# A change to a kernel

A Trainium2 kernel in raw Bass. Each change is traced through the code before it is run; then its result is given, and at the end why.

## The inputs

From the reference program:

~~~python
D_MODEL = 1024
BATCH = 1
SEQ = 256
DEPTH = 2
N_MIXERS = 2
N_CONV_LAYERS = (DEPTH + 1) // 2
N_ATTN_LAYERS = DEPTH // 2
D_FF = 2816
CONV_WIDTH = 31
DIFF_HEAD_DIM = 64
N_DIFF_HEADS = D_MODEL // (2 * DIFF_HEAD_DIM)
Q_BLOCK = 128
EPS = 1e-6
kernel_name = "hybrid_conformer_conv_diff_attn_macaron"
_drawn_inputs = setup_inputs
def setup_inputs(seed: int = 0) -> dict:
    key = jax.random.key(seed)
    ks = jax.random.split(key, 24)
    D, F, W, H, d = D_MODEL, D_FF, CONV_WIDTH, N_DIFF_HEADS, DIFF_HEAD_DIM
    NC, NA = N_CONV_LAYERS, N_ATTN_LAYERS
    nrm = lambda k, shape, s: jax.random.normal(k, shape, jnp.float32) * s
    gain = lambda k, shape: 1.0 + nrm(k, shape, 0.02)
    return {
        "x": nrm(ks[0], (BATCH, SEQ, D), 1.0),
        "ffn_norm": gain(ks[1], (DEPTH, 2, D)),
        "ffn_w_in": nrm(ks[2], (DEPTH, 2, D, 2 * F), D ** -0.5),
        "ffn_w_out": nrm(ks[3], (DEPTH, 2, F, D), F ** -0.5),
        "mix_norm": gain(ks[4], (DEPTH, D)),
        "conv_w_in": nrm(ks[5], (NC, D, 2 * D), D ** -0.5),
        "conv_b_in": nrm(ks[6], (NC, 2 * D), 0.02),
        "conv_dw": nrm(ks[7], (NC, W, D), W ** -0.5),
        "conv_dw_b": nrm(ks[8], (NC, D), 0.02),
        "conv_ln_g": gain(ks[9], (NC, D)),
        "conv_ln_b": nrm(ks[10], (NC, D), 0.02),
        "conv_w_out": nrm(ks[11], (NC, D, D), D ** -0.5),
        "conv_b_out": nrm(ks[12], (NC, D), 0.02),
        "attn_w_qkv": nrm(ks[13], (NA, D, 3 * D), D ** -0.5),
        "attn_q_norm": gain(ks[14], (NA, d)),
        "attn_k_norm": gain(ks[15], (NA, d)),
        "attn_lq1": nrm(ks[16], (NA, d), 0.1),
        "attn_lk1": nrm(ks[17], (NA, d), 0.1),
        "attn_lq2": nrm(ks[18], (NA, d), 0.1),
        "attn_lk2": nrm(ks[19], (NA, d), 0.1),
        "attn_subln_g": gain(ks[20], (NA, 2 * d)),
        "attn_w_out": nrm(ks[21], (NA, D, D), D ** -0.5),
    }
def setup_inputs(seed=0):
    import zlib
    import numpy as np
    out = dict(_drawn_inputs(seed))
    spreads = {}
    factors = {'ffn_norm': 3.373,
     'mix_norm': 2.917,
     'conv_b_in': 3.73,
     'conv_ln_g': 3.484,
     'conv_ln_b': 3.742,
     'attn_q_norm': 7.459,
     'attn_k_norm': 7.827,
     'attn_subln_g': 6.488}
    for name, (base, spread) in spreads.items():
        noise = np.random.default_rng([zlib.crc32(name.encode()), seed]).standard_normal(out[name].shape)
        drawn = base * np.exp(spread * noise) if base else spread * noise
        out[name] = __import__('jax').numpy.asarray(drawn.astype(out[name].dtype))
    for name, factor in factors.items():
        out[name] = (out[name] * factor).astype(out[name].dtype)
    return out
~~~

## The kernel

This version passes the check below. Parts that the changes do not touch are left out, as marked.

~~~python
import math
from contextlib import ExitStack
import numpy as np
import concourse.bass as bass
from concourse import mybir
ALU = mybir.AluOpType
ACT = mybir.ActivationFunctionType
F32 = mybir.dt.float32
F32R = mybir.dt.float32r
AX_X = mybir.AxisListType.X
P = 128
D = 1024
T = 256
TT = T // P
KT = D // P
F = 2816
W = 31
PAD = W - 1
H = 8
DH = 64
EPS = 1e-6
DEPTH = 2
LAMBDA_INIT = 0.8 - 0.6 * math.exp(-0.3 * 1)
HUGE = 3e38
FAR = 1e36
CH = 256
FCH = F // CH
BANK = 512
UNIT = 2048
HALF = UNIT // 2
RAW = 3
RING = 6
AHEAD = 4
MIX = 7552
VK = 3
ROWS = W + 3
PC = 64
GROUPS = (D - VK * P) // PC
SHIFTS = 16
LAG = SHIFTS - 1
HALVES = 2 * GROUPS
HALF_COLS = SHIFTS * PC
DIAG_RING = 4
STAGES = [("ffn", 0, 0, FCH), ("conv", 0, 0, 2 * D // BANK), ("ffn", 0, 1, FCH),
          ("ffn", 1, 0, FCH), ("attn", 1, 0, 3 * D // BANK), ("ffn", 1, 1, FCH)]
SECOND = {"ffn": FCH, "conv": KT // 2, "attn": KT // 2}
UNIT0, CHUNK0, OUT0, FFN0 = [], [], [], []
_u = _c = _o = _f = 0
for _kind, _, _, _chunks in STAGES:
# ... lines 50 to 57 left out
UNITS = _u
CONV, ATTN = 1, 4
POWERS = [("turn", 0, 0), ("turn", 1, 0), ("ln", 0, 0), ("turn", 2, 0), ("turn", 3, 0), ("turn", 4, 0)] \
    + [("qk", m, t) for m in range(4) for t in range(TT)] \
    + [("out", g, t) for g in range(2) for t in range(TT)] + [("turn", 5, 0)]
POWER_AT = {key: n for n, key in enumerate(POWERS)}
GROUP = 4
QKV_CHUNKS = [0, 2, 4, 1, 3, 5]
Q_OR_K = [0, 1, 3, 4]
STEPS = H * TT
EARLY = 4
TAPS_DONE = [VK * W - EARLY - 2, VK * W - EARLY - 1, VK * W]
def trunk(nc, x, ffn_norm, mix_norm, conv_b_in, conv_b_out,
          attn_q_norm, attn_k_norm, attn_lq1, attn_lk1, attn_lq2, attn_lk2, attn_subln_g,
          shape_consts, conv_table, conv_diags, units, out):
    with ExitStack() as ctx:
        def sb(name, shape, dt=F32):
            return ctx.enter_context(nc.sbuf_tensor(name, shape, dt))
        def sem(name):
            return ctx.enter_context(nc.semaphore(name))
        raw = [sb(f"raw{i}", [P, UNIT]) for i in range(RAW)]
        w_hi = [sb(f"w_hi{i}", [P, UNIT], F32R) for i in range(RING)]
        w_lo = [sb(f"w_lo{i}", [P, UNIT], F32R) for i in range(RING)]
        xs = sb("xs", [P, TT, D])
        xg = sb("xg", [P, TT, D])
        gain = sb("gain", [P, 2, D])
        a_hi = sb("a_hi", [P, KT, T], F32R)
        a_lo = sb("a_lo", [P, KT, T], F32R)
        h_hi = sb("h_hi", [P, 2, 2, T], F32R)
        h_lo = sb("h_lo", [P, 2, 2, T], F32R)
        hs = sb("hs", [P, 2, TT, CH])
        hid, sil = hs[:, 0, :, :], hs[:, 1, :, :]
        consts = sb("consts", [P, P + 2 * P])
        ident = consts[:, 0:P]
        dist = consts[:, P:3 * P]
        ss = sb("ss", [P, 6, TT, 2])
        rstd = sb("rstd", [P, 6, TT])
        msq = sb("msq", [P, 6, TT])
# ... lines 96 to 99 left out
        acc = ctx.enter_context(nc.psum_tensor("acc", [P, 4, BANK], F32))
        pg = ctx.enter_context(nc.psum_tensor("pg", [P, 2, BANK], F32))
        pt = ctx.enter_context(nc.psum_tensor("pt", [P, 2, BANK], F32))
# ... lines 103 to 110 left out
        cv = mix[:, at:at + KT * T].rearrange("p (k n) -> p k n", k=KT)
# ... lines 112 to 127 left out
        at += 1
        assert at <= MIX
        b_in = xg
        at = 0
        qT = mix[:, at:at + H * T].rearrange("p (h n) -> p h n", h=H)
        at += H * T
        kT = mix[:, at:at + H * T].rearrange("p (h n) -> p h n", h=H)
# ... lines 135 to 159 left out
        raw_ready = [sem(f"raw_ready{i}") for i in range(RAW)]
        hi_done = sem("hi_done")
        lo_done = sem("lo_done")
        unit_begun = sem("unit_begun")
        x_loaded = [sem(f"x_loaded{t}") for t in range(TT)]
        consts_loaded = sem("consts_loaded")
        gain0_loaded = sem("gain0_loaded")
        gain_loaded = [sem("gain_loaded0"), sem("gain_loaded1")]
        x_ready = sem("x_ready")
        xg_ready = sem("xg_ready")
        turned = sem("turned")
        a_hi_done = sem("a_hi_done")
        a_lo_done = sem("a_lo_done")
# ... lines 173 to 178 left out
        chunk_out = sem("chunk_out")
        hid_turned = sem("hid_turned")
        h_hi_done = sem("h_hi_done")
# ... lines 182 to 225 left out
        block = ctx.enter_context(nc.Block())
        def sums(g):
            return acc[:, 2 + g % 2, 0:P]
        def by_parity(j):
            return (pg, pt)[j // 2][:, j % 2, :].rearrange("p (i n) -> p i n", i=2)
        @block.sync
        def _(sp):
            def load(n):
                if n >= RAW:
                    sp.wait_ge(lo_done, 2 * (n - RAW + 1))
                sp.dma_start(raw[n % RAW][:, :], units[n]).then_inc(raw_ready[n % RAW], 16)
            for t in range(TT):
                sp.dma_start(xs[:, t, :], x[0, t * P:(t + 1) * P, :]).then_inc(x_loaded[t], 16)
            for n in range(UNITS):
                load(n)
            for half in range(2):
                for t in range(TT):
                    sp.wait_ge(x_ready, 4 * 5 + 2 * half + t + 1)
                    sp.dma_start(out[0, t * P:(t + 1) * P, half * BANK:(half + 1) * BANK],
                                 xs[:, t, half * BANK:(half + 1) * BANK]).then_inc(out_stored, 16)
            sp.wait_ge(out_stored, 16 * 4)
        @block.gpsimd
        def _(pool):
            gains = [ffn_norm[0, 0], mix_norm[0], ffn_norm[0, 1], ffn_norm[1, 0], mix_norm[1], ffn_norm[1, 1]]
            def load_gain(n):
                pool.dma_start(gain[:, n % 2, :], gains[n].partition_broadcast(P)).then_inc(gain_loaded[n % 2], 16)
# ... lines 252 to 259 left out
            for n, (kind, a, t) in enumerate(POWERS):
# ... lines 261 to 268 left out
                pool.wait_ge(mean_done, n + 1)
                nc.gpsimd.tensor_tensor(dst, src, exponent[:, 0:src.shape[-1]], ALU.pow).then_inc(power_done, 1)
                if kind == "turn" and a == 0:
                    pool.wait_ge(hi_done, 2 * 8)
                    load_gain(1)
                    pool.dma_start(table, conv_table).then_inc(table_loaded, 16)
                    pool.dma_start(b_out, conv_b_out[0].partition_broadcast(P)).then_inc(b_out_loaded, 16)
                if kind == "turn" and a < 4:
                    pool.wait_ge(xg_ready, 4 * (a + 1))
                    load_gain(a + 2)
                if kind == "turn" and a == 0:
                    for h in range(DIAG_RING):
# ... lines 281 to 295 left out
        def _(pe):
            def unit_ready(n, i=0):
                pe.wait_ge(lo_done, 2 * (n + 1) + i * 2 * RING)
# ... lines 299 to 307 left out
                    if ends is not None:
                        mm.then_inc(ends, 1)
            def first_unit(n, part, banks, hooks={}, i=0, norm=None):
                if n:
                    unit_ready(n, i)
                else:
                    pe.wait_ge(lo_done, 1)
                hi, lo = w_hi[n % RING], w_lo[n % RING]
                pieces = [(k, t) for k in range(4) for t in range(TT)]
                if norm is not None:
                    pieces.sort(key=lambda piece: piece[1])
                for j, (k, t) in enumerate(pieces):
                    if j in hooks:
                        hooks[j]()
                    if norm is not None and k == 0:
                        pe.wait_ge(a_lo_done, 4 * norm + 2 * part + t + 1)
                    if n == 0 and j == 2:
                        unit_ready(n)
                    kt = 4 * part + k
                    cols = slice(k * BANK, (k + 1) * BANK)
                    tok = slice(t * P, (t + 1) * P)
                    end = kt == KT - 1
                    products([banks[t]], a_hi[:, kt, tok], a_lo[:, kt, tok], [(hi[:, cols], lo[:, cols])],
                             kt == 0, end, j == 0, chunk_done if end else None)
            def second_unit(s, n, left, first, last, hooks={}, i=0, by_tile=False):
                unit_ready(n, i)
                hi, lo = w_hi[n % RING], w_lo[n % RING]
                def part(k, t, halves, end, begins):
                    s_hi, s_lo = left(k)
                    tok = slice(t * P, (t + 1) * P)
                    moves = [(hi[:, k * D + h * BANK:k * D + (h + 1) * BANK],
                              lo[:, k * D + h * BANK:k * D + (h + 1) * BANK]) for h in halves]
                    products([acc[:, 2 * t + h, :] for h in halves], s_hi[:, tok], s_lo[:, tok], moves,
                             first and k == 0, end, begins, acc_done if end else None)
                if last:
                    for h in range(2):
                        for t in range(TT):
                            if h == t == 1 and s + 1 < len(STAGES):
                                turn(s + 1, 0, 0)
                            for k in range(2):
                                part(k, t, (h,), k == 1, h == t == k == 0)
                else:
                    pieces = [(k, t) for k in range(2) for t in range(TT)]
                    if by_tile:
                        pieces.sort(key=lambda piece: piece[1])
                    for j, (k, t) in enumerate(pieces):
                        if j in hooks:
                            hooks[j]()
                        part(k, t, (0, 1), False, j == 0)
            def turn(r, half, t):
                pe.wait_ge(xg_ready, 4 * r + 2 * half + t + 1)
                if half:
                    pe.wait_ge(a_lo_done, 4 * r + t + 1)
                for k in range(4):
                    mm = pe.transpose(pt[:, t, k * P:(k + 1) * P],
                                      xg[:, t, half * BANK + k * P:half * BANK + (k + 1) * P], ident)
                mm.then_inc(turned, 1)
            def enter(s, banks):
                turn(s, 0, 1)
                first_unit(UNIT0[s], 0, banks, {5: lambda: turn(s, 1, 0), 6: lambda: turn(s, 1, 1)}, norm=s)
                first_unit(UNIT0[s] + 1, 1, banks, norm=s)
            def ffn(s):
                f, u, o0 = FFN0[s], UNIT0[s], OUT0[s]
                banks = [pg[:, t, :] for t in range(TT)]
                banks0 = [acc[:, 2 * t, :] for t in range(TT)]
                def turn_hidden(c, i=0):
                    pe.wait_ge(chunk_out, 2 * (o0 + c + 1) + i * 4)
                    for k in range(2):
                        for t in range(TT):
                            mm = pe.transpose(pt[:, 0, (2 * k + t) * P:(2 * k + t + 1) * P],
                                              hid[:, t, k * P:(k + 1) * P], ident)
                    mm.then_inc(hid_turned, 1)
                def hidden_ready(c, i=0):
                    pe.wait_ge(h_lo_done, FCH * f + c + 1 + i * 2)
                def left(slot):
                    return lambda k: (h_hi[:, slot, k, :], h_lo[:, slot, k, :])
                enter(s, banks0)
                def chunk(c, b, i, first):
                    if c > 1:
                        pe.wait_ge(chunk_out, 2 * (o0 + c) + i * 4)
                    n = u + 2 + 3 * (c - 1)
                    first_unit(n, 0, banks, {4: lambda: turn_hidden(c - 1, 0)} if first else {}, i)
                    first_unit(n + 1, 1, banks, {}, i)
                    hidden_ready(c - 1, i)
                    second_unit(s, n + 2, left((c - 1) % 2), first, False, {2: lambda: turn_hidden(c, i)}, i)
                chunk(1, 1, 0, True)
                chunk(2, 0, 0, False)
                with pe.Fori(0, (FCH - 3) // 2) as i:
                    chunk(3, 1, i, False)
                    chunk(4, 0, i, False)
                hidden_ready(FCH - 1)
                second_unit(s, u + 32, left((FCH - 1) % 2), False, True)
            def a_left(w):
                return lambda k: (a_hi[:, 2 * w + k, :], a_lo[:, 2 * w + k, :])
# ... lines 402 to 478 left out
            def attn(s):
# ... lines 480 to 580 left out
                second_unit(s, u + 14, a_left(2), False, False,
                            {1: lambda: turn_o(1, 1), 2: lambda: pe.wait_ge(o_lo_done, 4)}, by_tile=True)
                second_unit(s, u + 15, a_left(3), False, True)
            pe.wait_ge(consts_loaded, 16)
            turn(0, 0, 0)
            for s, (kind, _, _, _) in enumerate(STAGES):
                {"ffn": ffn, "conv": conv, "attn": attn}[kind](s)
        @block.scalar
        def _(act):
            def round_half(n, half, i=0):
                if half == 0:
                    act.wait_ge(raw_ready[n % RAW], 16 * (n // RAW + 1) + i * (16 * RING // RAW))
                    if n >= RING:
                        act.wait_ge(unit_begun, n - RING + 2 + i * RING)
                cols = slice(half * HALF, (half + 1) * HALF)
                nc.scalar.copy(w_hi[n % RING][:, cols], raw[n % RAW][:, cols]).then_inc(hi_done, 1)
            def tick(n, i=0, mid=None):
                if n + AHEAD < UNITS:
                    round_half(n + AHEAD, 0, i)
                if mid is not None:
                    mid()
                if n + AHEAD < UNITS:
                    round_half(n + AHEAD, 1, i)
            def turn(r, half, t):
                act.wait_ge(turned, 4 * r + 2 * half + t + 1)
                nc.scalar.copy(a_hi[:, 4 * half:4 * half + 4, t * P:(t + 1) * P],
                               pt[:, t, :].rearrange("p (k n) -> p k n", k=4)).then_inc(a_hi_done, 1)
            def square(r, half, t):
                if r == 0:
                    act.wait_ge(x_loaded[t], 16)
                else:
                    act.wait_ge(x_ready, 4 * (r - 1) + 2 * half + t + 1)
                if 4 * r + 2 * half + t >= 2:
                    act.wait_ge(ss_done, 4 * r + 2 * half + t - 1)
                nc.scalar.activation(junk[:, t, :], xs[:, t, half * BANK:(half + 1) * BANK], ACT.Square,
                                     accum_out=ss[:, r, t, half:half + 1]).then_inc(ss_done, 1)
            def enter(s):
                n = UNIT0[s] + AHEAD
                for half in range(2):
                    for t in range(TT):
                        turn(s, half, t)
                    for t in range(TT):
                        square(s, half, t)
                    round_half(n, half)
            def ffn(s):
                f, u, c0 = FFN0[s], UNIT0[s], CHUNK0[s]
                def gate(c, i=0):
                    for t in range(TT):
                        act.wait_ge(chunk_done, 2 * (c0 + c) + t + 1 + i * 4)
                        src = pg[:, t, 0:CH] if c else acc[:, 2 * t, 0:CH]
                        nc.scalar.activation(sil[:, t, :], src, ACT.Silu,
                                             scale=rstd[:, s, t:t + 1]).then_inc(silu_done, 1)
                def hidden(c, i=0):
                    act.wait_ge(hid_turned, FCH * f + c + 1 + i * 2)
                    nc.scalar.copy(h_hi[:, c % 2, :, :].rearrange("p k n -> p (k n)"), pt[:, 0, :]).then_inc(h_hi_done, 1)
                if s == 0:
                    for half in range(2):
                        for t in range(TT):
                            square(s, half, t)
                    for t in range(TT):
                        turn(s, 0, t)
                    for n in range(3):
                        round_half(n, 0)
                        round_half(n, 1)
                    for t in range(TT):
                        turn(s, 1, t)
                    round_half(3, 0)
                    round_half(3, 1)
                    tick(u)
                else:
                    enter(s)
                if s:
                    tick(u + 1)
                act.wait_ge(power_done, POWER_AT["turn", s, 0] + 1)
                gate(0)
                if s == 0:
                    tick(u + 1)
                tick(u + 2, 0, lambda: hidden(0))
                def chunk(c, i, skip_first):
                    n = u + 2 + 3 * (c - 1)
                    if not skip_first:
                        tick(n, i)
                    tick(n + 1, i)
                    gate(c, i)
                    tick(n + 2, i, lambda: hidden(c, i))
                chunk(1, 0, True)
                chunk(2, 0, False)
                peel = s == len(STAGES) - 1
                with act.Fori(0, (FCH - 3) // 2 - peel) as i:
                    chunk(3, i, False)
                    chunk(4, i, False)
                if peel:
                    chunk(FCH - 2, 0, False)
                    chunk(FCH - 1, 0, False)
                tick(u + 32)
            def conv(s):
                u, c0 = UNIT0[s], CHUNK0[s]
# ... lines 678 to 731 left out
            def attn(s):
# ... lines 733 to 757 left out
                def set_bias(h):
                    if h >= 2:
                        act.wait_ge(mx_done, 2 * h - 2)
                    nc.scalar.activation(bias[:, h % 2, :], dist, ACT.Copy, scale=-2.0 ** (-8.0 * (h + 1) / H)).then_inc(bias_set, 1)
# ... lines 762 to 797 left out
                tick(u + 1)
                act.wait_ge(lam_sum, 1)
                nc.scalar.activation(lsum, lsum, ACT.Exp).then_inc(lam_exp, 1)
                set_bias(0)
                set_bias(1)
                tick(u + 2)
                act.wait_ge(power_done, POWER_AT["turn", s, 0] + 1)
                take(0)
                tick(u + 3)
# ... lines 807 to 861 left out
                round_o(1, 1)
                tick(u + 14)
                tick(u + 15)
            act.dma_start(gain[:, 0, :], ffn_norm[0, 0].partition_broadcast(P)).then_inc(gain0_loaded, 16)
            act.dma_start(consts[:, :], shape_consts).then_inc(consts_loaded, 16)
            for s, (kind, _, _, _) in enumerate(STAGES):
                {"ffn": ffn, "conv": conv, "attn": attn}[kind](s)
        @block.vector
        def _(dve):
# ... lines 871 to 875 left out
            def power_ready(*key):
                dve.wait_ge(power_done, POWER_AT[key] + 1)
            def rest_half(n, half, i=0):
                dve.wait_ge(hi_done, 2 * n + half + 1 + i * 2 * RING)
                cols = slice(half * HALF, (half + 1) * HALF)
                nc.vector.tensor_tensor(w_lo[n % RING][:, cols], raw[n % RAW][:, cols],
                                        w_hi[n % RING][:, cols].bitcast(F32), ALU.subtract).then_inc(lo_done, 1)
            def tick(n, i=0, mid=None):
                if n + AHEAD < UNITS:
                    rest_half(n + AHEAD, 0, i)
                if mid is not None:
                    mid()
                if n + AHEAD < UNITS:
                    rest_half(n + AHEAD, 1, i)
            def update(r, half, t, scale):
                cols = slice(half * BANK, (half + 1) * BANK)
                dve.wait_ge(acc_done, 4 * (r - 1) + 2 * half + t + 1)
                nc.vector.scalar_tensor_tensor(out=xs[:, t, cols], in0=acc[:, 2 * t + half, :], scalar=scale,
                                               in1=xs[:, t, cols], op0=ALU.mult, op1=ALU.add).then_inc(x_ready, 1)
            def times_gain(r, half, t):
                cols = slice(half * BANK, (half + 1) * BANK)
                if r:
                    dve.wait_ge(x_ready, 4 * (r - 1) + 2 * half + t + 1)
                    dve.wait_ge(gain_loaded[r % 2], 16 * ((r + 1) // 2))
                else:
                    dve.wait_ge(x_loaded[t], 16)
                    dve.wait_ge(gain0_loaded, 16)
                nc.vector.tensor_tensor(xg[:, t, cols], xs[:, t, cols], gain[:, r % 2, cols], ALU.mult).then_inc(xg_ready, 1)
            def turn_rest(r, half, t):
                dve.wait_ge(a_hi_done, 4 * r + 2 * half + t + 1)
                dst = (slice(None), slice(4 * half, 4 * half + 4), slice(t * P, (t + 1) * P))
                nc.vector.tensor_tensor(a_lo[dst], pt[:, t, :].rearrange("p (k n) -> p k n", k=4),
                                        a_hi[dst].bitcast(F32), ALU.subtract).then_inc(a_lo_done, 1)
            def token_factors(r):
                dve.wait_ge(ss_done, 4 * (r + 1))
                link(nc.vector.tensor_tensor(msq[:, r, :], ss[:, r, :, 0], ss[:, r, :, 1], ALU.add))
                nc.vector.tensor_scalar(msq[:, r, :], msq[:, r, :], 1.0 / D, EPS, ALU.mult, ALU.add).then_inc(mean_done, 1)
            def enter(s, scale):
                if s == 0:
                    for half in range(2):
                        for t in range(TT):
                            times_gain(s, half, t)
                    for t in range(TT):
                        turn_rest(s, 0, t)
                    for n in range(3):
                        rest_half(n, 0)
                        rest_half(n, 1)
                    for t in range(TT):
                        turn_rest(s, 1, t)
                    token_factors(s)
                    rest_half(3, 0)
                    rest_half(3, 1)
# ... lines 928 to 940 left out
                token_factors(s)
                rest_half(n, 1)
            def ffn(s):
                f, u, c0 = FFN0[s], UNIT0[s], CHUNK0[s]
                def gated(c, i=0):
                    for t in range(TT):
                        dve.wait_ge(silu_done, 2 * (FCH * f + c) + t + 1 + i * 4)
                        src = pg[:, t, CH:2 * CH] if c else acc[:, 2 * t, CH:2 * CH]
                        nc.vector.scalar_tensor_tensor(out=hid[:, t, :], in0=src,
                                                       scalar=rstd[:, s, t:t + 1], in1=sil[:, t, :],
                                                       op0=ALU.mult, op1=ALU.mult).then_inc(chunk_out, 1)
                def hidden(c, i=0):
                    dve.wait_ge(h_hi_done, FCH * f + c + 1 + i * 2)
                    nc.vector.tensor_tensor(h_lo[:, c % 2, :, :].rearrange("p k n -> p (k n)"), pt[:, 0, :],
                                            h_hi[:, c % 2, :, :].rearrange("p k n -> p (k n)").bitcast(F32),
                                            ALU.subtract).then_inc(h_lo_done, 1)
                if s:
                    tick(u + 1)
                power_ready("turn", s, 0)
                gated(0)
                if s == 0:
                    tick(u + 1)
                tick(u + 2, 0, lambda: hidden(0))
                def chunk(c, i, skip_first):
                    n = u + 2 + 3 * (c - 1)
                    if not skip_first:
                        tick(n, i)
                    tick(n + 1, i)
                    gated(c, i)
                    tick(n + 2, i, lambda: hidden(c, i))
                chunk(1, 0, True)
                chunk(2, 0, False)
                peel = s == len(STAGES) - 1
                with dve.Fori(0, (FCH - 3) // 2 - peel) as i:
                    chunk(3, i, False)
                    chunk(4, i, False)
                if peel:
                    chunk(FCH - 2, 0, False)
                    chunk(FCH - 1, 0, False)
                tick(u + 32)
            def conv(s):
                u, c0 = UNIT0[s], CHUNK0[s]
# ... lines 983 to 1185 left out
NAMES = ["x", "ffn_norm", "mix_norm", "conv_b_in", "conv_b_out", "attn_q_norm", "attn_k_norm", "attn_lq1",
# ... lines 1187 to 1195 left out
    for s, (kind, layer, which, chunks) in enumerate(STAGES):
# ... lines 1197 to 1220 left out
def kernel(**inputs):
# ... lines 1222 to 1224 left out
    arrays, args = {}, []
    for name in NAMES:
        a = np.ascontiguousarray(inputs[name])
        arrays[f"in_{name}"] = a
        args.append(nc.dram_tensor(f"in_{name}", a.shape, mybir.dt.from_np(a.dtype), kind="ExternalInput").ap())
    away = np.arange(P)[:, None] + P - np.arange(2 * P)[None, :]
    consts = np.concatenate([np.eye(P), np.where(away < 0, FAR, away)], axis=1).astype(np.float32)
    arrays["in_consts"] = consts
    args.append(nc.dram_tensor("in_consts", consts.shape, F32, kind="ExternalInput").ap())
    table, spread = conv_layouts(*(np.asarray(inputs[n])[0] for n in ("conv_dw", "conv_dw_b", "conv_ln_g", "conv_ln_b")))
    for name, a in (("in_conv_table", table), ("in_conv_diags", spread)):
        arrays[name] = a
        args.append(nc.dram_tensor(name, a.shape, mybir.dt.from_np(a.dtype), kind="ExternalInput").ap())
# ... lines 1238 to 1240 left out
    args.append(nc.dram_tensor("in_units", a.shape, F32, kind="ExternalInput").ap())
    y = nc.dram_tensor("out_y", (1, T, D), F32, kind="ExternalOutput").ap()
# ... lines 1243 to 1245 left out
~~~

## The check

Each version is built for the chip and then run in the instruction-level simulator with its race detector on. The run must end, and the outputs must be finite and agree with the reference within bounds. A version can fail by a data race, a semaphore race, a deadlock, NaN or inf, wrong values, a read of memory that it has not written, or a refusal by the build. The simulator fills memory that was never written with NaN and refuses most reads of bytes that still belong to an earlier tile. The race detector takes semaphore waits and drains, with what follows from them, as order. Queue order serves between TensorE's matmuls and transposes, except in the row-tile case below; on another engine it does not order a compute instruction's write after an earlier compute instruction's read, whatever the distance. It also counts as data races, when nothing orders them, two engines on one PSUM bank and 32-partition quadrant, reads included; two matmuls from different row tiles of one tiling mode into one bank and quadrant; and two Pool instructions in which different Q7 cores both read or both write the same 16 partitions, the cores being counted from each operand's start partition. A wait on an engine's compute instruction covers its earlier compute instructions. Most reads of SBUF or PSUM bytes last written under another tensor's name are refused, padding included.

## Change 1, to the kernel above

~~~diff
--- before.py
+++ after.py
@@ -31,6 +31,8 @@
 RAW = 3
 RING = 6
 AHEAD = 4
+PIECED = 2
+WARM = (7, 4)
 MIX = 7552
 VK = 3
 ROWS = W + 3
@@ -69,7 +71,7 @@
 TAPS_DONE = [VK * W - EARLY - 2, VK * W - EARLY - 1, VK * W]
 def trunk(nc, x, ffn_norm, mix_norm, conv_b_in, conv_b_out,
           attn_q_norm, attn_k_norm, attn_lq1, attn_lk1, attn_lq2, attn_lk2, attn_subln_g,
-          shape_consts, conv_table, conv_diags, units, out):
+          shape_first, shape_dist, conv_table, conv_diags, units, out):
     with ExitStack() as ctx:
         def sb(name, shape, dt=F32):
             return ctx.enter_context(nc.sbuf_tensor(name, shape, dt))
@@ -87,9 +89,10 @@
         h_lo = sb("h_lo", [P, 2, 2, T], F32R)
         hs = sb("hs", [P, 2, TT, CH])
         hid, sil = hs[:, 0, :, :], hs[:, 1, :, :]
-        consts = sb("consts", [P, P + 2 * P])
-        ident = consts[:, 0:P]
-        dist = consts[:, P:3 * P]
+        first = sb("first", [P, P + KT])
+        ident = first[:, 0:P]
+        gain0 = first[:, P:P + KT]
+        dist = sb("dist", [P, 2 * P])[:, :]
         ss = sb("ss", [P, 6, TT, 2])
         rstd = sb("rstd", [P, 6, TT])
         msq = sb("msq", [P, 6, TT])
@@ -128,6 +131,7 @@
         at += 1
         assert at <= MIX
         b_in = xg
+        hT = cv[:, 0:2, :]
         at = 0
         qT = mix[:, at:at + H * T].rearrange("p (h n) -> p h n", h=H)
         at += H * T
@@ -161,9 +165,15 @@
         hi_done = sem("hi_done")
         lo_done = sem("lo_done")
         unit_begun = sem("unit_begun")
-        x_loaded = [sem(f"x_loaded{t}") for t in range(TT)]
-        consts_loaded = sem("consts_loaded")
-        gain0_loaded = sem("gain0_loaded")
+        x_loaded = [[sem(f"x_loaded{half}{t}") for t in range(TT)] for half in range(2)]
+        first_loaded = sem("first_loaded")
+        dist_loaded = sem("dist_loaded")
+        warm_set = sem("warm_set")
+        quarter_ready = [sem(f"quarter_ready{n}") for n in range(PIECED)]
+        even_hi_done = sem("even_hi_done")
+        even_lo_done = sem("even_lo_done")
+        tile_hi_done = sem("tile_hi_done")
+        tile_lo_done = sem("tile_lo_done")
         gain_loaded = [sem("gain_loaded0"), sem("gain_loaded1")]
         x_ready = sem("x_ready")
         xg_ready = sem("xg_ready")
@@ -234,9 +244,23 @@
                 if n >= RAW:
                     sp.wait_ge(lo_done, 2 * (n - RAW + 1))
                 sp.dma_start(raw[n % RAW][:, :], units[n]).then_inc(raw_ready[n % RAW], 16)
-            for t in range(TT):
-                sp.dma_start(xs[:, t, :], x[0, t * P:(t + 1) * P, :]).then_inc(x_loaded[t], 16)
-            for n in range(UNITS):
+            def load_quarter(n, k):
+                cols = slice(k * BANK, (k + 1) * BANK)
+                sp.dma_start(raw[n][:, cols], units[n][:, cols]).then_inc(quarter_ready[n], 16)
+            def load_x(half, t):
+                cols = slice(half * BANK, (half + 1) * BANK)
+                sp.dma_start(xs[:, t, cols], x[0, t * P:(t + 1) * P, cols]).then_inc(x_loaded[half][t], 16)
+            load_x(0, 0)
+            load_quarter(0, 0)
+            load_quarter(0, 1)
+            load_x(0, 1)
+            load_quarter(0, 2)
+            load_quarter(0, 3)
+            load_x(1, 0)
+            load_x(1, 1)
+            for k in range(4):
+                load_quarter(1, k)
+            for n in range(PIECED, UNITS):
                 load(n)
             for half in range(2):
                 for t in range(TT):
@@ -271,10 +295,12 @@
                 if kind == "turn" and a == 0:
                     pool.wait_ge(hi_done, 2 * 8)
                     load_gain(1)
+                    pool.dma_start(dist[:, :], shape_dist).then_inc(dist_loaded, 16)
                     pool.dma_start(table, conv_table).then_inc(table_loaded, 16)
                     pool.dma_start(b_out, conv_b_out[0].partition_broadcast(P)).then_inc(b_out_loaded, 16)
                 if kind == "turn" and a < 4:
-                    pool.wait_ge(xg_ready, 4 * (a + 1))
+                    if a:
+                        pool.wait_ge(xg_ready, 4 * a)
                     load_gain(a + 2)
                 if kind == "turn" and a == 0:
                     for h in range(DIAG_RING):
@@ -308,21 +334,30 @@
                     if ends is not None:
                         mm.then_inc(ends, 1)
             def first_unit(n, part, banks, hooks={}, i=0, norm=None):
-                if n:
+                early = norm == 0
+                if n >= 4:
                     unit_ready(n, i)
-                else:
-                    pe.wait_ge(lo_done, 1)
                 hi, lo = w_hi[n % RING], w_lo[n % RING]
                 pieces = [(k, t) for k in range(4) for t in range(TT)]
-                if norm is not None:
+                if early:
+                    pieces.sort(key=lambda piece: (piece[0] // 2, piece[1]))
+                elif norm is not None:
                     pieces.sort(key=lambda piece: piece[1])
                 for j, (k, t) in enumerate(pieces):
                     if j in hooks:
                         hooks[j]()
-                    if norm is not None and k == 0:
+                    if early:
+                        block = 2 * part + t
+                        if k == 3:
+                            pe.wait_ge(a_lo_done, block + 1)
+                        else:
+                            pe.wait_ge(tile_lo_done, 3 * block + k + 1)
+                    elif norm is not None and k == 0:
                         pe.wait_ge(a_lo_done, 4 * norm + 2 * part + t + 1)
-                    if n == 0 and j == 2:
-                        unit_ready(n)
+                    if early and k % 2 == 0:
+                        pe.wait_ge(even_lo_done, 2 * n + k // 2 + 1)
+                    elif n < 4:
+                        pe.wait_ge(lo_done, 2 * n + k // 2 + 1)
                     kt = 4 * part + k
                     cols = slice(k * BANK, (k + 1) * BANK)
                     tok = slice(t * P, (t + 1) * P)
@@ -355,14 +390,26 @@
                             hooks[j]()
                         part(k, t, (0, 1), False, j == 0)
             def turn(r, half, t):
-                pe.wait_ge(xg_ready, 4 * r + 2 * half + t + 1)
+                if r:
+                    pe.wait_ge(xg_ready, 4 * (r - 1) + 2 * half + t + 1)
+                else:
+                    pe.wait_ge(x_loaded[half][t], 16)
                 if half:
                     pe.wait_ge(a_lo_done, 4 * r + t + 1)
                 for k in range(4):
                     mm = pe.transpose(pt[:, t, k * P:(k + 1) * P],
-                                      xg[:, t, half * BANK + k * P:half * BANK + (k + 1) * P], ident)
+                                      (xg if r else xs)[:, t, half * BANK + k * P:half * BANK + (k + 1) * P], ident)
                 mm.then_inc(turned, 1)
+            def warm_up(count):
+                for _ in range(count):
+                    pe.matmul(pg[:, 0, :], h_hi[:, 0, 0, 0:P], h_hi[:, 0, :, :].rearrange("p k n -> p (k n)"),
+                              start=True, stop=True)
             def enter(s, banks):
+                if s == 0:
+                    first_unit(0, 0, banks, {2: lambda: turn(0, 0, 1), 4: lambda: turn(0, 1, 0)}, norm=0)
+                    turn(0, 1, 1)
+                    first_unit(1, 1, banks, norm=0)
+                    return
                 turn(s, 0, 1)
                 first_unit(UNIT0[s], 0, banks, {5: lambda: turn(s, 1, 0), 6: lambda: turn(s, 1, 1)}, norm=s)
                 first_unit(UNIT0[s] + 1, 1, banks, norm=s)
@@ -370,8 +417,9 @@
                 f, u, o0 = FFN0[s], UNIT0[s], OUT0[s]
                 banks = [pg[:, t, :] for t in range(TT)]
                 banks0 = [acc[:, 2 * t, :] for t in range(TT)]
-                def turn_hidden(c, i=0):
-                    pe.wait_ge(chunk_out, 2 * (o0 + c + 1) + i * 4)
+                def turn_last():
+                    c = FCH - 1
+                    pe.wait_ge(chunk_out, 2 * (o0 + c + 1))
                     for k in range(2):
                         for t in range(TT):
                             mm = pe.transpose(pt[:, 0, (2 * k + t) * P:(2 * k + t + 1) * P],
@@ -382,19 +430,21 @@
                 def left(slot):
                     return lambda k: (h_hi[:, slot, k, :], h_lo[:, slot, k, :])
                 enter(s, banks0)
-                def chunk(c, b, i, first):
+                def chunk(c, i, first, last=False):
                     if c > 1:
                         pe.wait_ge(chunk_out, 2 * (o0 + c) + i * 4)
                     n = u + 2 + 3 * (c - 1)
-                    first_unit(n, 0, banks, {4: lambda: turn_hidden(c - 1, 0)} if first else {}, i)
+                    first_unit(n, 0, banks, {}, i)
                     first_unit(n + 1, 1, banks, {}, i)
                     hidden_ready(c - 1, i)
-                    second_unit(s, n + 2, left((c - 1) % 2), first, False, {2: lambda: turn_hidden(c, i)}, i)
-                chunk(1, 1, 0, True)
-                chunk(2, 0, 0, False)
-                with pe.Fori(0, (FCH - 3) // 2) as i:
-                    chunk(3, 1, i, False)
-                    chunk(4, 0, i, False)
+                    second_unit(s, n + 2, left((c - 1) % 2), first, False, {2: turn_last} if last else {}, i)
+                chunk(1, 0, True)
+                chunk(2, 0, False)
+                with pe.Fori(0, (FCH - 3) // 2 - 1) as i:
+                    chunk(3, i, False)
+                    chunk(4, i, False)
+                chunk(FCH - 2, 0, False)
+                chunk(FCH - 1, 0, False, True)
                 hidden_ready(FCH - 1)
                 second_unit(s, u + 32, left((FCH - 1) % 2), False, True)
             def a_left(w):
@@ -581,15 +631,18 @@
                 second_unit(s, u + 14, a_left(2), False, False,
                             {1: lambda: turn_o(1, 1), 2: lambda: pe.wait_ge(o_lo_done, 4)}, by_tile=True)
                 second_unit(s, u + 15, a_left(3), False, True)
-            pe.wait_ge(consts_loaded, 16)
+            pe.wait_ge(warm_set, 1)
+            warm_up(WARM[0])
+            pe.wait_ge(first_loaded, 16)
             turn(0, 0, 0)
+            warm_up(WARM[1])
             for s, (kind, _, _, _) in enumerate(STAGES):
                 {"ffn": ffn, "conv": conv, "attn": attn}[kind](s)
         @block.scalar
         def _(act):
             def round_half(n, half, i=0):
                 if half == 0:
-                    act.wait_ge(raw_ready[n % RAW], 16 * (n // RAW + 1) + i * (16 * RING // RAW))
+                    act.wait_ge(raw_ready[n % RAW], 16 * (n // RAW + (n % RAW >= PIECED)) + i * (16 * RING // RAW))
                     if n >= RING:
                         act.wait_ge(unit_begun, n - RING + 2 + i * RING)
                 cols = slice(half * HALF, (half + 1) * HALF)
@@ -607,7 +660,7 @@
                                pt[:, t, :].rearrange("p (k n) -> p k n", k=4)).then_inc(a_hi_done, 1)
             def square(r, half, t):
                 if r == 0:
-                    act.wait_ge(x_loaded[t], 16)
+                    act.wait_ge(x_loaded[half][t], 16)
                 else:
                     act.wait_ge(x_ready, 4 * (r - 1) + 2 * half + t + 1)
                 if 4 * r + 2 * half + t >= 2:
@@ -630,20 +683,41 @@
                         src = pg[:, t, 0:CH] if c else acc[:, 2 * t, 0:CH]
                         nc.scalar.activation(sil[:, t, :], src, ACT.Silu,
                                              scale=rstd[:, s, t:t + 1]).then_inc(silu_done, 1)
-                def hidden(c, i=0):
+                def hidden(c, i=0, last=False):
                     act.wait_ge(hid_turned, FCH * f + c + 1 + i * 2)
-                    nc.scalar.copy(h_hi[:, c % 2, :, :].rearrange("p k n -> p (k n)"), pt[:, 0, :]).then_inc(h_hi_done, 1)
+                    nc.scalar.copy(h_hi[:, c % 2, :, :].rearrange("p k n -> p (k n)"),
+                                   pt[:, 0, :] if last else hT.rearrange("p k n -> p (k n)")).then_inc(h_hi_done, 1)
                 if s == 0:
+                    def tile(half, t, k):
+                        act.wait_ge(turned, 2 * half + t + 1)
+                        kt = 4 * half + k
+                        nc.scalar.activation(a_hi[:, kt, t * P:(t + 1) * P], pt[:, t, k * P:(k + 1) * P], ACT.Copy,
+                                             scale=gain0[:, kt:kt + 1]).then_inc(a_hi_done if k == 3 else tile_hi_done, 1)
+                    def quarter(n, k):
+                        act.wait_ge(quarter_ready[n], 16 * (k + 1))
+                        cols = slice(k * BANK, (k + 1) * BANK)
+                        nc.scalar.copy(w_hi[n][:, cols], raw[n][:, cols]).then_inc(hi_done if k % 2 else even_hi_done, 1)
+                    act.wait_ge(first_loaded, 16)
+                    tile(0, 0, 0)
+                    quarter(0, 0)
+                    tile(0, 0, 1)
+                    quarter(0, 1)
+                    tile(0, 0, 2)
+                    tile(0, 0, 3)
+                    for k in range(4):
+                        tile(0, 1, k)
+                    quarter(0, 2)
+                    quarter(0, 3)
+                    for t in range(TT):
+                        for k in range(4):
+                            tile(1, t, k)
+                    for k in range(4):
+                        quarter(1, k)
+                    round_half(2, 0)
+                    round_half(2, 1)
                     for half in range(2):
                         for t in range(TT):
                             square(s, half, t)
-                    for t in range(TT):
-                        turn(s, 0, t)
-                    for n in range(3):
-                        round_half(n, 0)
-                        round_half(n, 1)
-                    for t in range(TT):
-                        turn(s, 1, t)
                     round_half(3, 0)
                     round_half(3, 1)
                     tick(u)
@@ -656,22 +730,20 @@
                 if s == 0:
                     tick(u + 1)
                 tick(u + 2, 0, lambda: hidden(0))
-                def chunk(c, i, skip_first):
+                def chunk(c, i, skip_first, last=False):
                     n = u + 2 + 3 * (c - 1)
                     if not skip_first:
                         tick(n, i)
                     tick(n + 1, i)
                     gate(c, i)
-                    tick(n + 2, i, lambda: hidden(c, i))
+                    tick(n + 2, i, lambda: hidden(c, i, last))
                 chunk(1, 0, True)
                 chunk(2, 0, False)
-                peel = s == len(STAGES) - 1
-                with act.Fori(0, (FCH - 3) // 2 - peel) as i:
+                with act.Fori(0, (FCH - 3) // 2 - 1) as i:
                     chunk(3, i, False)
                     chunk(4, i, False)
-                if peel:
-                    chunk(FCH - 2, 0, False)
-                    chunk(FCH - 1, 0, False)
+                chunk(FCH - 2, 0, False)
+                chunk(FCH - 1, 0, False, True)
                 tick(u + 32)
             def conv(s):
                 u, c0 = UNIT0[s], CHUNK0[s]
@@ -798,6 +870,7 @@
                 tick(u + 1)
                 act.wait_ge(lam_sum, 1)
                 nc.scalar.activation(lsum, lsum, ACT.Exp).then_inc(lam_exp, 1)
+                act.wait_ge(dist_loaded, 16)
                 set_bias(0)
                 set_bias(1)
                 tick(u + 2)
@@ -862,8 +935,7 @@
                 round_o(1, 1)
                 tick(u + 14)
                 tick(u + 15)
-            act.dma_start(gain[:, 0, :], ffn_norm[0, 0].partition_broadcast(P)).then_inc(gain0_loaded, 16)
-            act.dma_start(consts[:, :], shape_consts).then_inc(consts_loaded, 16)
+            act.dma_start(first[:, :], shape_first).then_inc(first_loaded, 16)
             for s, (kind, _, _, _) in enumerate(STAGES):
                 {"ffn": ffn, "conv": conv, "attn": attn}[kind](s)
         @block.vector
@@ -894,12 +966,8 @@
                                                in1=xs[:, t, cols], op0=ALU.mult, op1=ALU.add).then_inc(x_ready, 1)
             def times_gain(r, half, t):
                 cols = slice(half * BANK, (half + 1) * BANK)
-                if r:
-                    dve.wait_ge(x_ready, 4 * (r - 1) + 2 * half + t + 1)
-                    dve.wait_ge(gain_loaded[r % 2], 16 * ((r + 1) // 2))
-                else:
-                    dve.wait_ge(x_loaded[t], 16)
-                    dve.wait_ge(gain0_loaded, 16)
+                dve.wait_ge(x_ready, 4 * (r - 1) + 2 * half + t + 1)
+                dve.wait_ge(gain_loaded[r % 2], 16 * ((r + 1) // 2))
                 nc.vector.tensor_tensor(xg[:, t, cols], xs[:, t, cols], gain[:, r % 2, cols], ALU.mult).then_inc(xg_ready, 1)
             def turn_rest(r, half, t):
                 dve.wait_ge(a_hi_done, 4 * r + 2 * half + t + 1)
@@ -912,16 +980,44 @@
                 nc.vector.tensor_scalar(msq[:, r, :], msq[:, r, :], 1.0 / D, EPS, ALU.mult, ALU.add).then_inc(mean_done, 1)
             def enter(s, scale):
                 if s == 0:
-                    for half in range(2):
-                        for t in range(TT):
-                            times_gain(s, half, t)
+                    def tile(half, t, k):
+                        block, kt = 2 * half + t, 4 * half + k
+                        if k == 3:
+                            dve.wait_ge(a_hi_done, block + 1)
+                        else:
+                            dve.wait_ge(tile_hi_done, 3 * block + k + 1)
+                        tok = slice(t * P, (t + 1) * P)
+                        nc.vector.scalar_tensor_tensor(out=a_lo[:, kt, tok], in0=pt[:, t, k * P:(k + 1) * P],
+                                                       scalar=gain0[:, kt:kt + 1], in1=a_hi[:, kt, tok].bitcast(F32),
+                                                       op0=ALU.mult, op1=ALU.subtract) \
+                            .then_inc(a_lo_done if k == 3 else tile_lo_done, 1)
+                    def quarter(n, k):
+                        if k % 2:
+                            dve.wait_ge(hi_done, 2 * n + k // 2 + 1)
+                        else:
+                            dve.wait_ge(even_hi_done, 2 * n + k // 2 + 1)
+                        cols = slice(k * BANK, (k + 1) * BANK)
+                        nc.vector.tensor_tensor(w_lo[n][:, cols], raw[n][:, cols], w_hi[n][:, cols].bitcast(F32),
+                                                ALU.subtract).then_inc(lo_done if k % 2 else even_lo_done, 1)
+                    nc.vector.memset(h_hi[:, 0, :, :], 0.0).then_inc(warm_set, 1)
+                    dve.wait_ge(first_loaded, 16)
+                    tile(0, 0, 0)
+                    quarter(0, 0)
+                    tile(0, 0, 1)
+                    quarter(0, 1)
+                    tile(0, 0, 2)
+                    tile(0, 0, 3)
+                    for k in range(4):
+                        tile(0, 1, k)
+                    quarter(0, 2)
+                    quarter(0, 3)
                     for t in range(TT):
-                        turn_rest(s, 0, t)
-                    for n in range(3):
-                        rest_half(n, 0)
-                        rest_half(n, 1)
-                    for t in range(TT):
-                        turn_rest(s, 1, t)
+                        for k in range(4):
+                            tile(1, t, k)
+                    for k in range(4):
+                        quarter(1, k)
+                    rest_half(2, 0)
+                    rest_half(2, 1)
                     token_factors(s)
                     rest_half(3, 0)
                     rest_half(3, 1)
@@ -941,7 +1037,7 @@
                 token_factors(s)
                 rest_half(n, 1)
             def ffn(s):
-                f, u, c0 = FFN0[s], UNIT0[s], CHUNK0[s]
+                f, u, c0, o0 = FFN0[s], UNIT0[s], CHUNK0[s], OUT0[s]
                 def gated(c, i=0):
                     for t in range(TT):
                         dve.wait_ge(silu_done, 2 * (FCH * f + c) + t + 1 + i * 4)
@@ -949,34 +1045,44 @@
                         nc.vector.scalar_tensor_tensor(out=hid[:, t, :], in0=src,
                                                        scalar=rstd[:, s, t:t + 1], in1=sil[:, t, :],
                                                        op0=ALU.mult, op1=ALU.mult).then_inc(chunk_out, 1)
-                def hidden(c, i=0):
+                def turn_hidden(c, i=0):
+                    dve.wait_ge(chunk_out, 2 * (o0 + c + 1) + i * 4)
+                    for a in range(4):
+                        for b in range(4):
+                            mm = nc.vector.transpose(
+                                hT[b * 32:(b + 1) * 32, :, :].rearrange("p k (t n) -> p k t n", t=TT)[:, :, :, a * 32:(a + 1) * 32],
+                                hid[a * 32:(a + 1) * 32, :, :].rearrange("p t (k n) -> p k t n", k=2)[:, :, :, b * 32:(b + 1) * 32])
+                    mm.then_inc(hid_turned, 1)
+                def hidden(c, i=0, last=False):
                     dve.wait_ge(h_hi_done, FCH * f + c + 1 + i * 2)
-                    nc.vector.tensor_tensor(h_lo[:, c % 2, :, :].rearrange("p k n -> p (k n)"), pt[:, 0, :],
+                    nc.vector.tensor_tensor(h_lo[:, c % 2, :, :].rearrange("p k n -> p (k n)"),
+                                            pt[:, 0, :] if last else hT.rearrange("p k n -> p (k n)"),
                                             h_hi[:, c % 2, :, :].rearrange("p k n -> p (k n)").bitcast(F32),
                                             ALU.subtract).then_inc(h_lo_done, 1)
                 if s:
                     tick(u + 1)
                 power_ready("turn", s, 0)
                 gated(0)
+                turn_hidden(0)
                 if s == 0:
                     tick(u + 1)
                 tick(u + 2, 0, lambda: hidden(0))
-                def chunk(c, i, skip_first):
+                def chunk(c, i, skip_first, last=False):
                     n = u + 2 + 3 * (c - 1)
                     if not skip_first:
                         tick(n, i)
                     tick(n + 1, i)
                     gated(c, i)
-                    tick(n + 2, i, lambda: hidden(c, i))
+                    if not last:
+                        turn_hidden(c, i)
+                    tick(n + 2, i, lambda: hidden(c, i, last))
                 chunk(1, 0, True)
                 chunk(2, 0, False)
-                peel = s == len(STAGES) - 1
-                with dve.Fori(0, (FCH - 3) // 2 - peel) as i:
+                with dve.Fori(0, (FCH - 3) // 2 - 1) as i:
                     chunk(3, i, False)
                     chunk(4, i, False)
-                if peel:
-                    chunk(FCH - 2, 0, False)
-                    chunk(FCH - 1, 0, False)
+                chunk(FCH - 2, 0, False)
+                chunk(FCH - 1, 0, False, True)
                 tick(u + 32)
             def conv(s):
                 u, c0 = UNIT0[s], CHUNK0[s]
@@ -1228,9 +1334,11 @@
         arrays[f"in_{name}"] = a
         args.append(nc.dram_tensor(f"in_{name}", a.shape, mybir.dt.from_np(a.dtype), kind="ExternalInput").ap())
     away = np.arange(P)[:, None] + P - np.arange(2 * P)[None, :]
-    consts = np.concatenate([np.eye(P), np.where(away < 0, FAR, away)], axis=1).astype(np.float32)
-    arrays["in_consts"] = consts
-    args.append(nc.dram_tensor("in_consts", consts.shape, F32, kind="ExternalInput").ap())
+    gain0 = np.asarray(inputs["ffn_norm"])[0, 0].reshape(KT, P).T
+    first = np.ascontiguousarray(np.concatenate([np.eye(P, dtype=np.float32), gain0], axis=1))
+    for name, a in (("in_first", first), ("in_dist", np.where(away < 0, FAR, away).astype(np.float32))):
+        arrays[name] = a
+        args.append(nc.dram_tensor(name, a.shape, F32, kind="ExternalInput").ap())
     table, spread = conv_layouts(*(np.asarray(inputs[n])[0] for n in ("conv_dw", "conv_dw_b", "conv_ln_g", "conv_ln_b")))
     for name, a in (("in_conv_table", table), ("in_conv_diags", spread)):
         arrays[name] = a
~~~

### Trace

1. The diff in order.
   - `PIECED`, `WARM` are added. `consts` becomes `first` [128,136] plus `dist` [128,256]. `hT = cv[:, 0:2, :]` lies in `mix`.
   - New semaphores: `x_loaded[half][t]`, `quarter_ready[n]`, even and tile hi/lo counters, `warm_set`, `first_loaded`, `dist_loaded`.
   - SP loads x in four parts and units 0 and 1 in quarters.
   - Pool loads `dist` and waits on `xg_ready` 4a.
   - PE gets new waits in `first_unit`, transposes of `xs` for stage 0, `warm_up` into `pg` bank 0, and `turn_last`. Its loop shrinks by one trip.
   - ACT gets `tile`, `quarter` and a new `raw_ready` count. `hidden` reads `hT`.
   - DVE mirrors this, adds a memset of `h_hi` slot 0, and does 32x32 transposes `hid` -> `hT`.
   - The host splits the constants in two.

2. Operands and names. `first` holds the identity in columns 0-127 and gain0 in 128-135. `reshape(KT, P).T` gives `gain0[p, kt]` = gain of feature 128·kt+p, which matches the partition of the transposed block. The argument order is `shape_first, shape_dist`, as appended. SBUF grows by 1568 - 1536 = 32 bytes; the total cannot be formed because allocations are left out.

3. `raw_ready` counts. n=2: 16·(0+1)=16, its first load. n=3: 16·(1+0)=16, the first full load into slot 0. n=4: 16. n=5: 16·2=32. All agree with `load(n)` starting at 2. `load(3)` waits `lo_done` 2, reached by quarters 1 and 3 of unit 0; the even quarters come earlier on DVE and are covered.

4. Gain. r=1 needs `gain_loaded[1]` 16; r=2 needs `gain_loaded[0]` 16, now the first load of slot 0. `load_gain(3)` waits `xg_ready` 4, after all four stage-1 products. No reader of slot 0 precedes `load_gain(2)`. This is consistent in the printed lines; part of `enter` is left out.

5. DVE transposes. The input of block (a,b) is `hid[32a+i, t, 128k+32b+j]`, the output `hT[32b+j, k, 128t+32a+i]`. Each 32-element run pairs with one block, and 16 instructions cover all of [128,2,256]. The values equal the former PE transposes. They wait for their own engine's `chunk_out`, so `hid` has landed.

6. Is `hT` overwritten while read? DVE's subtract in `hidden(c-1)` reads it. Before `turn_hidden(c)`, DVE waits for `chunk_out` of `gated(c)`, which follows that subtract in its queue; a wait on an instruction covers earlier ones. ACT's copy was awaited through `h_hi_done`. Both hazards are ordered.

7. Does `gated(c)` overwrite `hid` under the transposes of c-1? It waits `silu_done` of gate(c). ACT issues that after `hidden(c-1)`, which waited `hid_turned`. Ordered.

8. `h_hi` slot reuse has lost its PE signal. ACT `hidden(2)` writes slot 0, which PE reads in chunk 1's `second_unit`. ACT gate(2) first waits on `chunk_done` from chunk 2's `first_unit`, which is later on PE. The slot is free. `warm_up` reads slot 0 before any `chunk_done`, so the same chain protects it.

9. Loop counts: (11-3)//2-1=3 trips cover chunks 3-8; 9 and 10 follow on all three engines. `hid_turned` gets ten DVE increments plus one PE increment. PE's follows `chunk_out` of chunk 10, hence after transposes(9). No ambiguity.

10. Stage 0's `pt` banks. `pt` is [128,2,512] fp32, so `pt[:, t, :]` is one 2 KiB bank over all four quadrants. ACT issues `tile(0, 0, 0)`, `quarter(0, 0)`, `tile(0, 0, 1)`, `quarter(0, 1)`, `tile(0, 0, 2)`, `tile(0, 0, 3)`. Every tile reads bank t=0 at column offset 128k. DVE's `tile(0, 0, 0)` waits `tile_hi_done` 1 and reads `in0=pt[:, 0, 0:128]`, the same bank.

    What holds ACT's tile k=1 behind DVE's tile k=0? ACT waits `turned` 1, already met, and `quarter_ready[0]` 16, a DMA count. It waits on none of `tile_lo_done`, `a_lo_done` or `even_lo_done`. DVE's wait orders its read only after ACT's k=0, leaving it unordered with ACT's k=1.

    With k=2 and k=3 ACT has no quarter between them: `tile_hi_done` 3 releases DVE's k=2 read just as ACT starts k=3. The Trainium skill's PSUM page says that ScalarE and VectorE reads of one bank and quadrant collide even in disjoint columns. The check counts reads as well.

11. Did the former code have this overlap? It read the whole bank in one ACT copy, DVE followed on `a_hi_done`, and PE's refill waited `a_lo_done`. ACT's next access was to the other bank. The overlap is new. It recurs for t=1 and both halves: tiles (0,1,k), (1,t,k).

12. PE against these readers. `turn(0,1,0)` rewrites bank 0 after `a_lo_done` 1, which covers DVE's four reads, and each of those follows ACT's. `turn(0,1,1)` waits 2. These refills are clean.

13. Quarter DMAs. `load_quarter(0,0)` and `(0,1)` share `quarter_ready[0]` with nothing between, and ACT waits for 16, then 32. The Trainium skill's DMA page says that two DMAs in flight on one semaphore can fill each other's count, so 16 does not prove that quarter 0 landed. This is a second weakness, either an ambiguous wait or an unordered read of `raw`. How strictly one queue's DMAs are modelled is not printed.

14. Weighing. Transposes, loop splits and slot reuse hold. Two faults lie in the opening of stage 0. The quarter semaphore is met slightly earlier on ACT, but whether it is flagged depends on the treatment of same-queue DMAs. The bank overlap exists whatever that treatment, since no chain orders ACT's `tile(0,0,k+1)` against DVE's `tile(0,0,k)`. The forecast is a data race on a `pt` bank, with a semaphore race on `quarter_ready` as the main alternative.

Verdict before the run: it fails with a data race (chance of passing: 8 in 100).

### Result

The version was refused by the build.

~~~text
AssertionError: memset: ap has dtype dt.float32r, which MEMSET cannot write (the compiler back end fails NEFF generation with NCC_IXCG864, an ISA check); memset a float32 bitcast of the access pattern instead, ap.bitcast(dt.float32), which fills it with the constant's float32 bits (a float32r matmul truncates the low 12 mantissa bits of whatever the tile holds)
  line 1351, in kernel: trunk(nc, *args, y)
  line 941, in trunk: @block.vector
  line 1287, in _: enter(s, 0.5 if s and STAGES[s - 1][0] == "ffn" else 1.0)
  line 1002, in enter: nc.vector.memset(h_hi[:, 0, :, :], 0.0).then_inc(warm_set, 1)
~~~

## Trying a fix

The build refuses `nc.vector.memset(h_hi[:, 0, :, :], 0.0)`: `h_hi` is declared with `F32R`, and MEMSET cannot write `float32r`. The change added this line to feed `warm_up`; no step of the trace checked its dtype, and it is the only memset that the change adds. A `bitcast(F32)` view writes the same zero bits, and the matmuls keep their float32r operands. Two faults of the change lie behind the refusal. As step 10 found, DVE may read a `pt` bank while ACT reads it; waiting for `a_hi_done` at `block + 1` puts every DVE read of a block after ACT's four. As step 13 found, four unordered DMAs share `quarter_ready[n]`; each quarter needs its own semaphore, because 16 cannot name which quarter landed.

~~~diff
--- before.py
+++ after.py
@@ -170,5 +170,5 @@
         dist_loaded = sem("dist_loaded")
         warm_set = sem("warm_set")
-        quarter_ready = [sem(f"quarter_ready{n}") for n in range(PIECED)]
+        quarter_ready = [[sem(f"quarter_ready{n}{k}") for k in range(4)] for n in range(PIECED)]
         even_hi_done = sem("even_hi_done")
         even_lo_done = sem("even_lo_done")
@@ -247,5 +247,5 @@
             def load_quarter(n, k):
                 cols = slice(k * BANK, (k + 1) * BANK)
-                sp.dma_start(raw[n][:, cols], units[n][:, cols]).then_inc(quarter_ready[n], 16)
+                sp.dma_start(raw[n][:, cols], units[n][:, cols]).then_inc(quarter_ready[n][k], 16)
             def load_x(half, t):
                 cols = slice(half * BANK, (half + 1) * BANK)
@@ -695,5 +695,5 @@
                                              scale=gain0[:, kt:kt + 1]).then_inc(a_hi_done if k == 3 else tile_hi_done, 1)
                     def quarter(n, k):
-                        act.wait_ge(quarter_ready[n], 16 * (k + 1))
+                        act.wait_ge(quarter_ready[n][k], 16)
                         cols = slice(k * BANK, (k + 1) * BANK)
                         nc.scalar.copy(w_hi[n][:, cols], raw[n][:, cols]).then_inc(hi_done if k % 2 else even_hi_done, 1)
@@ -983,8 +983,5 @@
                     def tile(half, t, k):
                         block, kt = 2 * half + t, 4 * half + k
-                        if k == 3:
-                            dve.wait_ge(a_hi_done, block + 1)
-                        else:
-                            dve.wait_ge(tile_hi_done, 3 * block + k + 1)
+                        dve.wait_ge(a_hi_done, block + 1)
                         tok = slice(t * P, (t + 1) * P)
                         nc.vector.scalar_tensor_tensor(out=a_lo[:, kt, tok], in0=pt[:, t, k * P:(k + 1) * P],
@@ -1000,5 +997,5 @@
                         nc.vector.tensor_tensor(w_lo[n][:, cols], raw[n][:, cols], w_hi[n][:, cols].bitcast(F32),
                                                 ALU.subtract).then_inc(lo_done if k % 2 else even_lo_done, 1)
-                    nc.vector.memset(h_hi[:, 0, :, :], 0.0).then_inc(warm_set, 1)
+                    nc.vector.memset(h_hi[:, 0, :, :].bitcast(F32), 0.0).then_inc(warm_set, 1)
                     dve.wait_ge(first_loaded, 16)
                     tile(0, 0, 0)
~~~

The memset becomes a legal float32 write of zeros. ACT reaches its fourth tile of a block without waiting for DVE's work on that block, so the later DVE start closes no cycle, and PE still follows tile by tile. Six more semaphores are taken. What remains is the left-out lines: other users of `mix` beneath `hT`, of `xg_ready`, or of `dist`, and whether the build accepts the four-dimensional DVE transposes. A pass is more likely than not. Chance of passing: 64 in 100.

The patched version passed the check.

The run confirms that the float32 view is accepted; the patched version was not run on a chip. The patch cures the fault. No run tested the bank or quarter hunks alone, so no run shows whether either was needed. DVE gives up overlap with ACT inside each stage 0 block: in the first, its `quarter(0, 0)` and `quarter(0, 1)` also wait for ACT's fourth tile. `tile_hi_done` is left without a waiter.

## Why change 1 failed

The deciding rule comes from the message, which also offers the float32 bitcast as the form that the build takes. Slicing keeps a tile's declared dtype, so the view of slot 0 inherits the one given to `sb`. The assertion is raised while `enter` for stage 0 emits DVE's instructions, so the version was never simulated and no run tested its waits, banks or values. Before the change, the printed lines wrote `h_hi` only by `nc.scalar.copy`, in `hidden`.

On a chip. The build refuses this version, so no program exists and nothing reaches a chip.

The trace in hindsight. Step 2 is headed "Operands and names" but covers only `first`, the gain, the argument order and the SBUF growth. Step 1 had listed "a memset of `h_hi` slot 0" and step 8 followed that slot's reuse, yet none asked whether MEMSET may write the tile's dtype. The declaration with `F32R` and the `.bitcast(F32)` on `a_hi` and `w_hi` reads in the same vector code were printed and called for that question.

Step 14 ranked only run-time faults, although a refusal by the build precedes every one of them.

The two faults of steps 10 and 13 follow from the printed code, but no run showed either: the refusal came first, and the patched version mends both together with the memset. Step 13 left its point open, although it had already cited the rule that closes it. A wait for 16 does not count the next quarter's increments, and those are ordered neither after that wait nor after the increments that it counts. One queue does not change this, since a DMA's packets may be spread over engines.

To carry over. When a change adds a memset, look up the dtype of the access pattern that it writes: MEMSET cannot write float32r, so a memset of such a tile goes through a float32 bitcast. Settle such operand checks before ranking races, because the build meets them first.
